# A change to a kernel

A Trainium2 kernel in raw Bass. Each change is traced through the code before it is run; then its result is given, and at the end why.

## The inputs

From the reference program:

~~~python
D_MODEL = 2048
BATCH = 1
SEQ = 256
DEPTH = 1
N_BRANCH = 4
MIX_W = D_MODEL // 4
POOL_GROUPS = 4
POOL_WINDOWS = (2, 4, 8, 16)
POOL_GC = MIX_W // POOL_GROUPS
POOL_OUT = D_MODEL // POOL_GROUPS
CONF_W = MIX_W
CONF_KERNEL = 31
SC_W = MIX_W
SC_KERNEL = 3
FN_GROUPS = 4
FN_GC = MIX_W // FN_GROUPS
OFF_A = 0
OFF_B = OFF_A + MIX_W
OFF_C = OFF_B + 2 * CONF_W
OFF_D = OFF_C + 3 * SC_W
OFF_G = OFF_D + MIX_W
N_IN = OFF_G + N_BRANCH * D_MODEL
N_GROUPS = 4
EXPERTS_PER_GROUP = 8
N_EXPERTS = N_GROUPS * EXPERTS_PER_GROUP
TOP_K = 2
D_EXPERT = D_MODEL // 4
EXPERT_BLOCK = 128
EPS = 1e-6
kernel_name = "hybrid_pool_conformer_shortconv_fnet_hmoe_adaln"
_drawn_inputs = setup_inputs
def setup_inputs(seed: int = 0) -> dict:
    key = jax.random.key(seed)
    ks = iter(jax.random.split(key, 32))
    L, D = DEPTH, D_MODEL
    def nrm(shape, scale):
        return jax.random.normal(next(ks), shape, jnp.float32) * scale
    return {
        "x": nrm((BATCH, SEQ, D), 1.0),
        "c": nrm((BATCH, D), 1.0),
        "ada_w": nrm((L, D, 6 * D), 0.5 * D ** -0.5),
        "ada_b": nrm((L, 6 * D), 0.01),
        "norm1_g": 1.0 + nrm((L, D), 0.02),
        "w_in": nrm((L, D, N_IN), D ** -0.5),
        "pool_w": nrm((L, POOL_GROUPS, POOL_GC, POOL_OUT), POOL_GC ** -0.5),
        "pool_scale": 1.0 + nrm((L, D), 0.02),
        "conf_dw_w": nrm((L, CONF_KERNEL, CONF_W), CONF_KERNEL ** -0.5),
        "conf_dw_b": nrm((L, CONF_W), 0.01),
        "conf_ln_g": 1.0 + nrm((L, CONF_W), 0.02),
        "conf_ln_b": nrm((L, CONF_W), 0.01),
        "conf_w_out": nrm((L, CONF_W, D), CONF_W ** -0.5),
        "sc_conv_w": nrm((L, SC_KERNEL, SC_W), SC_KERNEL ** -0.5),
        "sc_w_out": nrm((L, SC_W, D), SC_W ** -0.5),
        "fnet_w_out": nrm((L, MIX_W, D), MIX_W ** -0.5),
        "w_o": nrm((L, D, D), D ** -0.5),
        "norm2_g": 1.0 + nrm((L, D), 0.02),
        "rg_w": nrm((L, D, N_GROUPS), D ** -0.5),
        "rg_b": nrm((L, N_GROUPS), 0.01),
        "re_w": nrm((L, D, N_EXPERTS), D ** -0.5),
        "re_b": nrm((L, N_EXPERTS), 0.01),
        "exp_w1": nrm((L, N_EXPERTS, D, D_EXPERT), D ** -0.5),
        "exp_w3": nrm((L, N_EXPERTS, D, D_EXPERT), D ** -0.5),
        "exp_w2": nrm((L, N_EXPERTS, D_EXPERT, D), D_EXPERT ** -0.5),
        "final_g": 1.0 + nrm((D,), 0.02),
    }
def setup_inputs(seed=0):
    import zlib
    import numpy as np
    out = dict(_drawn_inputs(seed))
    spreads = {}
    factors = {'pool_scale': 16.62,
     'conf_dw_b': 8.0,
     'conf_ln_g': 21.099,
     'conf_ln_b': 34.809,
     'rg_b': 22.033,
     're_b': 30.777,
     'final_g': 7.459,
     'norm2_g': 4.314}
    for name, (base, spread) in spreads.items():
        noise = np.random.default_rng([zlib.crc32(name.encode()), seed]).standard_normal(out[name].shape)
        drawn = base * np.exp(spread * noise) if base else spread * noise
        out[name] = __import__('jax').numpy.asarray(drawn.astype(out[name].dtype))
    for name, factor in factors.items():
        out[name] = (out[name] * factor).astype(out[name].dtype)
    return out
~~~

## The kernel

This version passes the check below. Parts that the changes do not touch are left out, as marked.

~~~python
from contextlib import ExitStack
# ... lines 2 to 7 stand in the diff
AX_X = mybir.AxisListType.X
P = 128
D = 2048
S = 256
KT = D // P
TT = S // P
MIX = D // 4
MT = MIX // P
N_BRANCH = 4
GROUPS, PER_GROUP = 4, 8
NE = GROUPS * PER_GROUP
F = D // 4
FT = F // P
# ... lines 21 to 23 left out
OFF_A, OFF_B, OFF_C, OFF_D, OFF_G = 0, MIX, 3 * MIX, 6 * MIX, 7 * MIX
SLOT = 4096
N_SLOT = 7
W_SLOTS = 4
BW = 4
ADA_SLOTS = 2
# ... lines 30 to 44 stand in the diff
          exp_w2, final_g, keep_consts, mix_consts, iota_const, out):
    with ExitStack() as ctx:
        def sb(name, shape, dt=F32):
# ... lines 48 to 53 stand in the diff
        r_m = sb("r_m", [P, 4096 + 2048 + 2176 + 2048])
        r_c = sb("r_c", [P, N_MIXC])
        keep = sb("keep", [P, N_KEEP])
        col = sb("col", [P, N_COL])
        mod = sb("mod", [P, 6, KT])
        scale1 = sb("scale1", [P, KT])
        scale2 = sb("scale2", [P, KT])
        ccol = sb("ccol", [P, KT])
        stat = sb("stat", [P, 32])
        def slot(s):
            return ring[:, s, :]
        hT = r_h[:, :].rearrange("p (c t) -> p c t", c=KT)
        x1 = r_h[:, :].rearrange("p (t d) -> p t d", t=TT)
        brT = r_b[:, :].rearrange("p (b c t) -> p b c t", b=N_BRANCH, c=MT)
        xn2 = r_b[:, :].rearrange("p (t d) -> p t d", t=TT)
# ... lines 69 to 77 left out
        diag = r_m[:, 6144:6144 + 2048].rearrange("p (c k) -> p c k", c=KT)
        junk = r_m[:, 6144:6144 + 2048]
        acc = r_m[:, 8320:8320 + 2048]
        iota = r_m[:, 8320:8320 + 512]
        YS = r_m[:, 0:KT * PADDED].rearrange("p (c j) -> p c j", c=KT)
# ... lines 83 to 96 stand in the diff
        crow = ring[0:KT, 0, 384:512]
        lg = sb("lg", [P, TT, 36])
        lrow = sb("lrow", [1, 36])
        ra = sb("ra", [P, TT, 4, PER_GROUP])
        m1 = sb("m1", [P, TT, 4, PER_GROUP])
        m2 = sb("m2", [P, TT, 4, PER_GROUP])
        r8 = sb("r8", [P, TT, 5, PER_GROUP])
# ... lines 104 to 111 stand in the diff
        const_in = sem("const_in")
        mixc_in = sem("mixc_in")
        x_loaded = sem("x_loaded")
        ada_in = [sem(f"ada_in{i}") for i in range(ADA_FIRST)]
        ada2_in = [sem(f"ada2_in{i}") for i in range(ADA_SLOTS)]
# ... lines 117 to 128 left out
        y_done = sem("y_done")
# ... lines 130 to 149 left out
        x1_ready = sem("x1_ready")
        xn2_ready = sem("xn2_ready")
        h2_t = sem("h2_t")
# ... lines 153 to 156 left out
        mask_ready = sem("mask_ready")
        pos_done = sem("pos_done")
        cnt_ready = sem("cnt_ready")
        start_done = sem("start_done")
        table_ready = sem("table_ready")
# ... lines 162 to 179 stand in the diff
        comb_done = sem("comb_done")
        x2_ready = sem("x2_ready")
        sq_done = sem("sq_done")
        fin_ready = sem("fin_ready")
        fg_in = sem("fg_in")
        out_done = sem("out_done")
        acc_step = sem("acc_step")
# ... lines 187 to 192 left out
        out_v = out.rearrange("(t p) d -> p t d", p=P)
        e1_v = exp_w1.rearrange("e (k p) n -> e p k n", p=P)
        e3_v = exp_w3.rearrange("e (k p) n -> e p k n", p=P)
        e2_v = exp_w2.rearrange("e (k p) n -> e p k n", p=P)
# ... lines 197 to 208 left out
        def _(sp):
            def load_ada(v, k, s, done):
                sp.dma_start(slot(s).rearrange("p (k n) -> p k n", k=2),
                             ada_v[:, 2 * k:2 * k + 2, bass.ds(v * D, D)]).then_inc(done, 16)
# ... lines 213 to 216 left out
            sp.dma_start(x_in, x_v).then_inc(x_loaded, 16)
            for n in range(ADA0):
                if n >= ADA_FIRST:
                    sp.wait_ge(acc_step, 2 * (n - ADA_FIRST + 1))
                load_ada(n // 8, n % 8, 3 + n % ADA_FIRST, ada_in[n % ADA_FIRST])
            sp.wait_ge(cols_ready, 2)
            for q in range(G0):
                if q == 3:
                    sp.wait_ge(acc_step, 2 * (13))
                if q >= W_SLOTS:
                    sp.wait_ge(w_used, q - W_SLOTS + 1)
                load_w(q, q % 2, UNIT_COLS[q // 2])
            def gate_loads(g, i):
                for j in range(4):
                    if j == 0 and g is None:
                        sp.wait_ge(acc_step, 2 * (14))
                        sp.dma_start(slot(BW)[:, 0:2048].rearrange("p (q n) -> p q n", q=4),
                                     pool_w.rearrange("q c n -> c q n")).then_inc(bw_in, 16)
                    elif j % 2 == 0 and g is not None:
                        sp.wait_ge(y_done, 4 * g + j)
# ... lines 237 to 239 left out
                    for half in range(2):
                        q = 2 * j + half
                        sp.wait_ge(w_used, G0 + q - W_SLOTS + 1 + 8 * i)
                        load_w(G0 + q, half, OFF_G + j * MIX + i * D)
                    for k in (2 * j, 2 * j + 1):
                        sp.wait_ge(acc_step, 2 * (ADA0 + k - ADA_SLOTS + 1 + 8 * i))
# ... lines 246 to 249 left out
            for n in range(8):
                if n == 2:
                    sp.wait_ge(w_used, 2 * (UNITS))
                    sp.dma_start(x1, x_v).then_inc(x_again, 16)
                if n == 3:
                    sp.wait_ge(mod_ready, 6)
                    sp.dma_start(iota, iota_const).then_inc(iota_in, 16)
                    sp.dma_start(rw[:, :, 0:4], rg_w.rearrange("(k p) n -> p k n", p=P)).then_inc(iota_in, 16)
                    sp.dma_start(rw[:, :, 4:36], re_w.rearrange("(k p) n -> p k n", p=P)).then_inc(iota_in, 16)
# ... lines 259 to 295 stand in the diff
            pe.wait_ge(const_in, 16 * 13)
            nc.tensor.transpose(ps[:, 7, 0:128], prow[:, 0, :], ident)
            nc.tensor.transpose(ps[:, 7, 128:168], prow[0:40, 1, :], ident[0:40, 0:40])
            nc.tensor.transpose(ps[:, 7, 168:168 + CONF_K * MT], prow[0:CONF_K * MT, 2, :],
                                ident[0:CONF_K * MT, 0:CONF_K * MT])
            nc.tensor.transpose(ps[:, 7, 320:336], crow, ident[0:KT, 0:KT]).then_inc(cols_t, 1)
# ... lines 302 to 310 left out
            def sum_ada(n, bank):
                pe.wait_ge(acc_step, 16 * (n + 1))
# ... lines 313 to 409 left out
            with pe.Fori(1, N_BRANCH) as g:
                for j in range(4):
# ... lines 412 to 428 left out
                    last.then_inc(y_done, 1)
# ... lines 430 to 454 left out
            pe.wait_ge(x1_ready, 8)
            for t in range(TT):
                pe.wait_ge(xn2_ready, t + 1)
            for b in range(8):
# ... lines 459 to 462 left out
                last.then_inc(h2_t, 1)
# ... lines 464 to 472 left out
            mall = ra[:, :, :, :].rearrange("p t g e -> p t (g e)")
            mm(ps[:, 1, 0:32], tri, mall[:, 0, :], start=True, stop=True)
            mm(ps[:, 1, 32:64], ones, mall[:, 0, :], start=True, stop=False)
            mm(ps[:, 1, 32:64], tri, mall[:, 1, :], start=False, stop=True)
            mm(ps[0:32, 2, 0:P], mall[:, 0, :], ones, start=True, stop=False)
# ... lines 478 to 535 stand in the diff
                    pe.wait_ge(yT_savedV, 1)
                if i >= 2:
                    pe.wait_ge(yT_savedA, i - 1)
                    pe.wait_ge(yT_savedV, i)
                for k in range(KT):
# ... lines 541 to 556 left out
        def _(act):
            A = nc.scalar.activation
# ... lines 559 to 572 left out
            for dst, src in small:
                act.dma_start(dst, src).then_inc(const_in, 16)
# ... lines 575 to 579 left out
            A(stat[:, 2:4], stat[:, 2:4], ACT.Sqrt).then_inc(root_done, 1)
            act.wait_ge(root_done, 1)
            for t in range(TT):
                A(x_in[:, t, :], x_in[:, t, :], ACT.Copy, scale=stat[:, 2 + t:3 + t]).then_inc(xn_ready, 1)
            for b in range(8):
                act.wait_ge(xT_done, b + 1)
                A(r_h[:, b * 512:(b + 1) * 512], ps[:, b, :], ACT.Copy).then_inc(xT_saved, 1)
# ... lines 587 to 593 left out
            A(tmp[0], ps[:, 0:2, :], ACT.Sigmoid).then_inc(unit_saved, 1)
            act.wait_ge(w_used, 2 * (3))
            act.wait_ge(unit_saved, 2)
            A(tmp[0], ps[:, 0:2, :], ACT.Copy).then_inc(unit_saved, 1)
            act.wait_ge(conv_done, 2)
            act.wait_ge(sc_done, 1)
            A(pq[:, :, 0:S], brT[:, 1, :, :], ACT.Square).then_inc(ln_step, 1)
            act.wait_ge(inv_ready, 2)
            A(tmp[1][:, 0:S], tmp[1][:, 0:S], ACT.Sqrt).then_inc(root_done, 1)
# ... lines 603 to 608 left out
            A(tmp[0], ps[:, 4:6, :], ACT.Copy).then_inc(unit_saved, 1)
            act.wait_ge(w_used, 2 * (7))
            A(tmp[1], ps[:, 0:2, :], ACT.Copy).then_inc(unit_saved, 1)
            for q in range(4):
                act.wait_ge(dft_done, q + 1)
                act.wait_ge(ln_sum, 2)
                A(pq[:, q, :], ps[:, (2, 3, 6, 7)[q], :], ACT.Copy).then_inc(dft_saved, 1)
            act.wait_ge(pool_done, 1)
            A(r_b[:, 0:1024], ps[:, 0:2, :], ACT.Copy).then_inc(pool_ready, 1)
            def gate(done, n, y_before):
                act.wait_ge(w_used, 2 * (done))
                act.wait_ge(y_saved, y_before)
                A(tmp[n % 2], ps[:, u_bank(n):u_bank(n) + 2, :], ACT.Sigmoid).then_inc(unit_saved, 1)
            for j in range(4):
                gate(N_UNIT + j + 1, N_UNIT + j, max(j - 1, 0))
                if j == 0:
                    act.wait_ge(dft_done, 5)
                    A(r_b[:, 3072:4096], ps[:, 2:4, :], ACT.Copy).then_inc(dft_saved, 1)
# ... lines 627 to 631 left out
            A(gt1row, ps[:, 4:8, :], ACT.Copy).then_inc(row_saved, 1)
            for t in range(TT):
                act.wait_ge(x1_ready, 4 * t + 4)
                act.wait_ge(sq_done, 2 + t)
                A(junk, x1[:, t, :], ACT.Square, accum_out=stat[:, 4 + t:5 + t]).then_inc(sq_done, 1)
            for t in range(TT):
                r = stat[:, 6 + t:7 + t]
                act.wait_ge(inv_ready, 3 + t)
# ... lines 640 to 645 stand in the diff
                    A(h2T[:, k, :], tiles(b, 1)[:, k % 2, :], ACT.Identity, bias=mod[:, SH2, k:k + 1],
                      scale=scale2[:, k:k + 1]).then_inc(h2_ready, 1)
            act.wait_ge(r_ask, 1)
# ... lines 649 to 672 stand in the diff
                act.wait_ge(yT_done, i + 1)
                A(yn[:, i, 0:1024], ps[:, b:b + 2, :], ACT.Copy).then_inc(yT_savedA, 1)
            for t in range(TT):
                for n in range(4):
# ... lines 677 to 683 stand in the diff
        @block.vector
        def _(v):
            V = nc.vector
            steps = [0]
            def step(ins):
                steps[0] += 1
                ins.then_inc(chain_v, 1)
                v.wait_ge(chain_v, steps[0])
# ... lines 692 to 697 left out
            V.reciprocal(stat[:, 2:4], stat[:, 2:4]).then_inc(inv_ready, 1)
            def ada_chunk(s, k, first):
                w = slot(s).rearrange("p (k n) -> p k n", k=2)
                for i in range(2):
                    kk = 2 * k + i
# ... lines 703 to 708 left out
            for n in range(ADA0):
# ... lines 710 to 712 left out
                for i, ins in enumerate(ada_chunk(3 + n % ADA_FIRST, n % 8, n % 8 == 0)):
                    ins.then_inc(acc_step, 1)
                    v.wait_ge(acc_step, 2 * n + i + 1)
                if n % 8 == 7:
                    m = n // 8
                    v.wait_ge(summed, m + 1)
                    V.tensor_tensor(mod[:, m, :], ps[:, 2, 0:KT], col[:, C_ADA + m * KT:C_ADA + (m + 1) * KT],
                                    ALU.add).then_inc(mod_ready, 1)
            v.wait_ge(mod_ready, 2)
            V.scalar_tensor_tensor(out=scale1[:, :], in0=mod[:, SC1, :], scalar=1.0, in1=col[:, C_N1:C_N1 + KT],
                                   op0=ALU.add, op1=ALU.mult).then_inc(cols_ready, 1)
            V.memset(r_m[:, 6144:6144 + MT * (S + CONF_K - 1) + MT * (S + SC_K - 1)], 0.0).then_inc(cols_ready, 1)
# ... lines 725 to 728 left out
            v.sem_inc(unit_saved, 1)
# ... lines 730 to 767 left out
            V.tensor_tensor(brT[:, 1, :, :], brT[:, 1, :, :], mrow.unsqueeze(1).broadcast_to([P, MT, S]),
                            ALU.subtract).then_inc(conv_done, 1)
            v.wait_ge(w_used, 2 * (5))
            V.tensor_tensor(brT[:, 2, :, :], tiles(0), z, ALU.mult).then_inc(unit_saved, 1)
            v.wait_ge(ln_sum, 2)
            step(V.tensor_scalar(mrow, ps[:, y_bank(4), 0:S], 1.0 / MIX, EPS, ALU.mult, ALU.add))
            v.sem_inc(ln_step, 1)
            V.reciprocal(mrow, mrow).then_inc(inv_ready, 1)
            v.wait_ge(root_done, 2)
            V.tensor_tensor(brT[:, 1, :, :], brT[:, 1, :, :], mrow.unsqueeze(1).broadcast_to([P, MT, S]),
                            ALU.mult).then_inc(conv_done, 1)
            def ada_two(i, j):
                for k in (2 * j, 2 * j + 1):
# ... lines 781 to 783 left out
                    for a, ins in enumerate(ada_chunk(5 + k % 2, k, k == 0)):
                        ins.then_inc(acc_step, 1)
                        v.wait_ge(acc_step, 2 * ADA0 + 2 * k + a + 1 + 16 * i)
            for j in range(4):
                n = N_UNIT + j
                ada_two(0, j)
                v.wait_ge(y_done, j + 1)
# ... lines 791 to 796 left out
            with v.Fori(1, N_BRANCH) as g:
                v.wait_ge(summed, 2 + g)
                V.tensor_tensor(mod[:, bass.ds(g + 1, 1), :].rearrange("p a k -> p (a k)"), ps[:, y_bank(N_UNIT), 0:KT],
                                col[:, bass.ds(C_ADA + (g + 1) * KT, KT)], ALU.add).then_inc(mod_ready, 1)
                for j in range(4):
                    n = N_UNIT + j
                    ada_two(g, j)
                    v.wait_ge(y_done, 4 * g + j + 1)
                    v.wait_ge(unit_saved, n + 1 + 4 * g)
                    gy = tmp[n % 2]
                    V.tensor_tensor(gy, ps[:, y_bank(n):y_bank(n) + 2, :].rearrange("p b n -> p (b n)"), gy,
                                    ALU.mult).then_inc(merge_step, 1)
# ... lines 809 to 811 left out
                    V.tensor_tensor(m, m, gy, ALU.add).then_inc(y_saved, 1)
            v.wait_ge(mod_ready, 5)
            v.wait_ge(dft_done, 5)
            V.tensor_tensor(diag, ident.unsqueeze(1).broadcast_to([P, KT, P]),
                            mod[:, GT1, :].unsqueeze(2).broadcast_to([P, KT, P]), ALU.mult).then_inc(diag_ready, 1)
            v.wait_ge(summed, 6)
            V.tensor_tensor(mod[:, GT2, :], ps[:, 2, 0:KT], col[:, C_ADA + GT2 * KT:C_ADA + (GT2 + 1) * KT],
                            ALU.add).then_inc(mod_ready, 1)
            step(V.scalar_tensor_tensor(out=scale2[:, :], in0=mod[:, SC2, :], scalar=1.0, in1=col[:, C_N2:C_N2 + KT],
                                        op0=ALU.add, op1=ALU.mult))
            v.wait_ge(x_again, 16)
            v.wait_ge(row_saved, 1)
            for t in range(TT):
                for n in range(4):
# ... lines 826 to 833 stand in the diff
                V.reciprocal(stat[:, 6 + t:7 + t], stat[:, 6 + t:7 + t]).then_inc(inv_ready, 1)
            for b in range(1, 8, 2):
                v.wait_ge(h2_t, b + 1)
                for k in (2 * b, 2 * b + 1):
                    V.tensor_scalar(h2T[:, k, :], tiles(b, 1)[:, k % 2, :], scale2[:, k:k + 1], mod[:, SH2, k:k + 1],
                                    ALU.mult, ALU.add).then_inc(h2_ready, 1)
# ... lines 840 to 849 left out
            V.tensor_tensor(r8[:, :, 0, 0:4], lg[:, :, 0:4], b8(rs[:, 0, :], 4), ALU.subtract).then_inc(r_ask, 1)
# ... lines 851 to 870 left out
            v.sem_inc(r_ask, 1)
# ... lines 872 to 877 left out
            flat = "p t g e -> p (t g e)"
            V.tensor_tensor(ra[:, :, :, :].rearrange(flat), m1[:, :, :, :].rearrange(flat),
                            m2[:, :, :, :].rearrange(flat), ALU.add).then_inc(mask_ready, 1)
# ... lines 881 to 887 left out
            step(V.tensor_scalar(ct[:, 1, :], ct[:, 0, :], float(NWIN), 1.0, ALU.is_gt, ALU.add))
            for w in range(2, MAXWIN):
                ins = V.scalar_tensor_tensor(out=ct[:, 1, :], in0=ct[:, 0, :], scalar=float(w * NWIN), in1=ct[:, 1, :],
                                             op0=ALU.is_gt, op1=ALU.add)
                if w < MAXWIN - 1:
# ... lines 893 to 899 stand in the diff
            for m, r in ((m1, 13), (m2, 14)):
# ... lines 901 to 916 stand in the diff
                step(V.scalar_tensor_tensor(out=sel[:, t, 0:PAIRS], in0=iota, scalar=rs[:, 14, t:t + 1],
# ... lines 918 to 961 stand in the diff
                b = 4 * (i % 2) + 2
                v.wait_ge(yT_done, i + 1)
                V.tensor_copy(yn[:, i, 1024:2048], ps[:, b:b + 2, :].rearrange("p b n -> p (b n)")).then_inc(yT_savedV, 1)
# ... lines 965 to 972 stand in the diff
                r = stat[:, 16 + t:17 + t]
                step(V.tensor_reduce(r, stat[:, 8 + 4 * t:12 + 4 * t], AX_X, ALU.add))
                step(V.tensor_scalar(r, r, 1.0 / D, EPS, ALU.mult, ALU.add))
# ... lines 976 to 982 stand in the diff
    keep = np.zeros((P, N_KEEP), np.float32)
    keep[:, 0:128] = np.eye(P)
# ... lines 985 to 990 stand in the diff
        left = w // 2
        lo, hi = np.clip(t - left, 0, S), np.clip(t + w - left, 0, S)
        inside = (t[:, None] >= lo[None, :]) & (t[:, None] < hi[None, :])
        pool[:, q, :] = inside / (hi - lo)[None, :] - np.eye(S)
    a = 2 * np.pi * (np.outer(t, t) % S) / S
# ... lines 996 to 1029 left out
~~~

## The check

Each version is built for the chip and then run in the instruction-level simulator with its race detector on. The run must end, and the outputs must be finite and agree with the reference within bounds. A version can fail by a data race, a semaphore race, a deadlock, NaN or inf, wrong values, a read of memory that it has not written, or a refusal by the build. The simulator fills memory that was never written with NaN and refuses most reads of bytes that still belong to an earlier tile.

## Change 1, to the kernel above

~~~diff
--- before.py
+++ after.py
@@ -2,6 +2,8 @@
 import concourse.bass as bass
 from concourse import mybir
 F32 = mybir.dt.float32
+F32R = mybir.dt.float32r
+BF16 = mybir.dt.bfloat16
 I32 = mybir.dt.int32
 ALU = mybir.AluOpType
 ACT = mybir.ActivationFunctionType
@@ -30,15 +32,20 @@
 ADA_FIRST = 4
 NWIN = 64
 MAXWIN = S // NWIN
+PIECES = 16
+RING2 = 4
 PAIRS = S * 2
 PADDED = PAIRS + NWIN
+MAXPASS = NE + (PAIRS - 1) // (NWIN + 1)
+NPT = MAXPASS + 1
 C_N1, C_ADA, C_N2 = 0, 16, 112
 C_PS, C_DWB, C_LNG, C_LNB, C_SCW = 128, 144, 148, 152, 156
 C_DW = 168
 N_COL = C_DW + CONF_K * MT
 SH1, SC1, GT1, SH2, SC2, GT2 = range(6)
 K_ID, K_ONE, K_TRI, K_IO8 = 0, 128, 256, 384
-N_KEEP = 400
+K_II, K_IDX, K_PASS = 400, 464, 465
+N_KEEP = K_PASS + MAXPASS
 N_MIXC = 1024 * 3 + 256
 def build(nc, x, c, ada_w, ada_b, norm1_g, w_in, pool_w, pool_scale, conf_dw_w, conf_dw_b, conf_ln_g,
           conf_ln_b, branch_w, sc_conv_w, w_o, norm2_g, rg_w, rg_b, re_w, re_b, exp_w1, exp_w3,
@@ -48,6 +55,7 @@
             return ctx.enter_context(nc.sbuf_tensor(name, shape, dt))
         def sem(name):
             return ctx.enter_context(nc.semaphore(name))
+        base = (nc.sbuf_base + 31) // 32 * 32
         ring = sb("ring", [P, N_SLOT, SLOT])
         r_h = sb("r_h", [P, KT * S])
         r_b = sb("r_b", [P, KT * S])
@@ -83,14 +91,28 @@
         e0 = KT * PADDED
         rw = r_m[:, e0:e0 + KT * 36].rearrange("p (c n) -> p c n", c=KT)
         silu_sb = r_m[:, e0 + 576:e0 + 832]
-        hid = r_m[:, e0 + 832:e0 + 1088].rearrange("p (f n) -> p f n", f=FT)
         pool_c = r_c[:, 0:2048].rearrange("p (s q t) -> p s q t", s=TT, q=4)
         dftp = r_c[:, 2048:3072].rearrange("p (s n) -> p s n", s=TT)
         dftc = r_c[:, 3072:3328]
-        sel = r_c[:, 0:TT * PADDED].rearrange("p (t j) -> p t j", t=TT)
-        wT = r_c[:, 1152:2176].rearrange("p (i t) -> p i t", i=4)
-        xe = r_c[:, 2176:3200].rearrange("p (c n) -> p c n", c=KT)
-        sel_e = r_c[:, 3200:3328].rearrange("p (t n) -> p t n", t=TT)
+        def at(name, shape, dt, offset):
+            return nc.alloc_sbuf_tensor_at(name, shape, dt, offset=base + offset)
+        def chunk(s):
+            return ring[:, s // 2, (s % 2) * 2048:(s % 2 + 1) * 2048]
+        w_hi = at("w_hi", [P, 2, 1024], F32R, 65536)
+        w_lo = at("w_lo", [P, 2, 1024], F32R, 73728)
+        xe = at("xe", [P, KT, 2 * NWIN], F32R, 81920)
+        xparts = at("xparts", [P, 3, TT, D], BF16, 90112)
+        sel = r_c[:, 0:576].bitcast(BF16).rearrange("p (t j) -> p t j", t=TT)
+        sel_e = r_c[:, 576:640].bitcast(BF16).rearrange("p (t n) -> p t n", t=TT)
+        wT = r_c[:, 640:1664].rearrange("p (i t) -> p i t", i=4)
+        hid = r_c[:, 1664:2176].rearrange("p (f n) -> p f n", f=FT)
+        xs = r_c[:, 2176:3200].rearrange("p (c n) -> p c n", c=KT)
+        h_sb = [r_b[:, 0:512], r_b[:, 512:1024]]
+        selw = r_b[:, 1024:3072]
+        fgrow = r_b[:, 2048:4096]
+        squares = r_b[:, 0:2048]
+        remain = r_b
+        ii = keep[:, K_II:K_II + 64]
         ident, ones, tri = keep[:, 0:128], keep[:, 128:256], keep[:, 256:384]
         io8 = keep[:, 384:400].rearrange("p (t e) -> p t e", t=TT)
         prow = ring[:, 0, 0:384].rearrange("p (a b) -> p a b", a=3)
@@ -104,8 +126,11 @@
         rs = sb("rs", [P, 16, TT])
         ct = sb("ct", [32, 2, P])
         st = sb("st", [P, 3, NE])
-        tab = sb("tab", [1, 4, NE], I32)
-        wtab = sb("wtab", [1, (MAXWIN - 1) * NE], I32)
+        etab = sb("etab", [1, NPT], I32)
+        otab = sb("otab", [1, NPT + 1], I32)
+        ntab = sb("ntab", [1, 1], I32)
+        ec = sb("ec", [32, 16])
+        eh = sb("eh", [32, 3, MAXPASS])
         ps = ctx.enter_context(nc.psum_tensor("ps", [P, 8, 512], F32))
         def tiles(b, n=2):
             return ps[:, b:b + n, :].rearrange("p b (h t) -> p (b h) t", t=S)
@@ -162,18 +187,30 @@
         selw_ready = sem("selw_ready")
         selw_t = sem("selw_t")
         wT_ready = sem("wT_ready")
-        exp_in = [sem(f"exp_in{i}") for i in range(6)]
-        exp_free = [sem(f"exp_free{i}") for i in range(6)]
+        w13_in = [sem(f"w13_in{i}") for i in range(RING2)]
+        w2_in = [sem(f"w2_in{i}") for i in range(RING2)]
+        hi_done = sem("hi_done")
+        lo_done = sem("lo_done")
+        piece_used = sem("piece_used")
+        w2_used = sem("w2_used")
         sel_ready = sem("sel_ready")
         gathered = sem("gathered")
-        xe_mul = sem("xe_mul")
+        xe_step = sem("xe_step")
+        xs_ready = sem("xs_ready")
+        xhi_done = sem("xhi_done")
         xe_ready = sem("xe_ready")
-        h1_done = sem("h1_done")
-        h3_done = sem("h3_done")
+        h1_saved = sem("h1_saved")
+        h3_saved = sem("h3_saved")
+        t1_done = sem("t1_done")
+        t3_done = sem("t3_done")
         silu_done = sem("silu_done")
         hid_ready = sem("hid_ready")
-        ye_done = sem("ye_done")
         ye_saved = sem("ye_saved")
+        parts_sub = sem("parts_sub")
+        parts_act = sem("parts_act")
+        col_done = sem("col_done")
+        pass_hot = sem("pass_hot")
+        pass_done = sem("pass_done")
         yT_done = sem("yT_done")
         yT_savedA = sem("yT_savedA")
         yT_savedV = sem("yT_savedV")
@@ -259,37 +296,56 @@
                 sp.wait_ge(w_used, WO0 + n - W_SLOTS + 1)
                 sp.dma_start(slot((WO0 + n) % W_SLOTS).rearrange("p (k n) -> p k n", k=2),
                              wo_v[:, 2 * n:2 * n + 2, :]).then_inc(w_in_sem[(WO0 + n) % W_SLOTS], 16)
-            def load_expert(e, s):
-                if s < 4:
-                    src = (e1_v, e3_v)[s // 2][bass.ds(e, 1), :, 8 * (s % 2):8 * (s % 2) + 8, :]
-                    dst = slot(s).rearrange("p (k n) -> p k n", k=8)
-                else:
-                    src = e2_v[bass.ds(e, 1), :, 2 * (s - 4):2 * (s - 4) + 2, :]
-                    dst = slot(s).rearrange("p (k n) -> p k n", k=2)
-                sp.dma_start(dst, src.rearrange("e p k n -> (e p) k n")).then_inc(exp_in[s], 16)
-            for s in (4, 5, 2, 3, 0, 1):
-                if s == 4:
-                    sp.wait_ge(y_done, 16)
-                elif s == 5:
-                    sp.wait_ge(acc_step, 2 * (6 * 8))
-                elif s == 1:
+            def load_w13(e, c, p):
+                src = (e1_v, e3_v)[c // 4][bass.ds(e, 1), :, 4 * (c % 4):4 * (c % 4) + 4, :]
+                sp.dma_start(chunk(c % 4).rearrange("p (k n) -> p k n", k=4), src.rearrange("e p k n -> (e p) k n")
+                             ).then_inc(w13_in[c % 4], 16)
+            def load_w2(e, j):
+                src = e2_v[bass.ds(e, 1), :, j, :]
+                sp.dma_start(chunk(4 + j), src.rearrange("e p n -> (e p) n")).then_inc(w2_in[j], 16)
+            for s in (2, 3, 0, 1):
+                if s == 1:
                     sp.wait_ge(wo_done, 8)
                 else:
                     sp.wait_ge(w_used, WO0 + 5 + (s - 2) % 4)
-                load_expert(0, s)
-            with sp.Fori(1, NE) as e:
-                for s in range(6):
-                    sp.wait_ge(exp_free[s], e)
-                    load_expert(e, s)
-            sp.dma_start(slot(6)[:, 0:D], final_g.rearrange("(o d) -> o d", o=1).broadcast_to([P, D])
-                         ).then_inc(fg_in, 16)
+                for h in range(2):
+                    if s < 2:
+                        load_w13(0, 2 * s + h, 0)
+                    else:
+                        load_w2(0, 2 * (s - 2) + h)
+            sp.wait_ge(table_ready, 1)
+            n_pass = sp.value_load(ntab[0:1, 0:1], min_val=NE, max_val=MAXPASS)
+            with sp.Fori(0, MAXPASS) as p:
+                with sp.If(p < n_pass):
+                    e = sp.value_load(etab[0:1, bass.ds(p, 1)], min_val=0, max_val=NE - 1)
+                    with sp.If(p > 0):
+                        for c in range(4):
+                            sp.wait_ge(lo_done, 16 * p + 2 * c + 2)
+                            load_w13(e, c, p)
+                    for c in range(4, 8):
+                        sp.wait_ge(lo_done, 16 * p + 2 * c + 2)
+                        load_w13(e, c, p)
+                    with sp.If(p > 0):
+                        for j in range(4):
+                            sp.wait_ge(w2_used, 4 * p + j + 1)
+                            load_w2(e, j)
+            sp.wait_ge(selw_t, 1)
+            sp.dma_start(fgrow, final_g.rearrange("(o d) -> o d", o=1).broadcast_to([P, D])).then_inc(fg_in, 16)
             for t in range(TT):
                 sp.wait_ge(fin_ready, t + 1)
-                sp.dma_start(out_v[:, t, :], slot(2 + t // 2)[:, (t % 2) * D:(t % 2 + 1) * D]).then_inc(out_done, 16)
+                sp.dma_start(out_v[:, t, :], slot(2)[:, t * D:(t + 1) * D]).then_inc(out_done, 16)
             sp.wait_ge(out_done, 32)
         @block.gpsimd
         def _(pool):
             pool.dma_start(r_c[:, :], mix_consts).then_inc(mixc_in, 16)
+            flat = "p t d -> p (t d)"
+            for i in range(2):
+                pool.wait_ge(parts_act, i + 1)
+                dst = remain[:, :] if i == 0 else xparts[:, 2, :, :].rearrange(flat)
+                if i == 0:
+                    pool.wait_ge(h2_t, 8)
+                nc.gpsimd.tensor_tensor(dst, r_b[:, :], xparts[:, i, :, :].rearrange(flat),
+                                        ALU.subtract).then_inc(parts_sub, 1)
         @block.tensor
         def _(pe):
             mm = nc.tensor.matmul
@@ -478,58 +534,63 @@
             mm(ps[0:32, 2, 0:P], mall[:, 1, :], ones, start=False, stop=True).then_inc(pos_done, 1)
             pe.wait_ge(cnt_ready, 1)
             mm(ps[:, 3, 0:32], ct[:, 0, :], tri[0:32, 0:32], start=True, stop=True)
-            mm(ps[:, 3, 32:64], ct[:, 1, :], tri[0:32, 0:32], start=True, stop=True)
-            mm(ps[:, 3, 64:96], ct[:, 1, :], ident[0:32, 0:32], start=True, stop=True).then_inc(start_done, 1)
+            mm(ps[0:32, 3, 32:33], tri[0:32, 0:32], ct[:, 0, 0:1], start=True, stop=True)
+            mm(ps[0:32, 3, 33:34], tri[0:32, 0:32], ct[:, 1, 0:1], start=True, stop=True).then_inc(start_done, 1)
+            pe.wait_ge(pass_hot, 1)
+            mm(ps[0:1, 2, 0:MAXPASS], keep[0:32, K_IDX:K_IDX + 1], eh[:, 0, :], start=True, stop=True)
+            mm(ps[0:1, 2, 64:64 + MAXPASS], ones[0:32, 0:1], eh[:, 1, :], start=True, stop=True)
+            mm(ps[0:1, 2, 128:129], ones[0:32, 0:1], ct[:, 1, 0:1], start=True, stop=True).then_inc(pass_done, 1)
             pe.wait_ge(selw_ready, 1)
             for i in range(4):
                 for t in range(TT):
                     last = nc.tensor.transpose(tiles(4)[:, i, t * P:(t + 1) * P],
-                                               slot(6)[:, t * PAIRS + i * P:t * PAIRS + (i + 1) * P], ident)
+                                               selw[:, t * PAIRS + i * P:t * PAIRS + (i + 1) * P], ident)
             last.then_inc(selw_t, 1)
             pe.wait_ge(wT_ready, 1)
             gat = ps[:, 0:2, :].rearrange("p b (c n) -> p (b c) n", n=NWIN)
-            ye = ps[:, 4:6, :].rearrange("p b (c n) -> p (b c) n", n=NWIN)
-            def expert_pass(e, p, free):
-                pe.wait_ge(sel_ready, p + 1)
+            ye = ps[:, 4:8, :].rearrange("p b (c n) -> p (b c) n", n=P)
+            def gather():
                 for k in range(KT):
                     for t in range(TT):
-                        last = mm(gat[:, k, :], xn2[:, t, k * P:(k + 1) * P], sel_e[:, t, :],
-                                  start=(t == 0), stop=(t == TT - 1))
+                        for i in range(3):
+                            last = mm(gat[:, k, :], xparts[:, i, t, k * P:(k + 1) * P], sel_e[:, t, :],
+                                      start=(t == 0 and i == 0), stop=(t == TT - 1 and i == 2))
                 last.then_inc(gathered, 1)
-                pe.wait_ge(xe_ready, p + 1)
-                for s in range(4):
-                    pe.wait_ge(exp_in[s], 16 * e + 16)
-                    w = slot(s).rearrange("p (k n) -> p k n", k=8)
-                    for kk in range(8):
-                        k = 8 * (s % 2) + kk
-                        for f in range(FT):
-                            last = mm(ps[:, 2 + s // 2, f * NWIN:(f + 1) * NWIN], w[:, kk, f * P:(f + 1) * P],
-                                      xe[:, k, :], start=(k == 0 and f == 0), stop=(k == KT - 1),
-                                      skip_group_check=True)
-                    if s % 2:
-                        last.then_inc((h1_done, h3_done)[s // 2], 1)
-                    elif free:
-                        last.then_inc(exp_free[s], 1)
-                pe.wait_ge(hid_ready, p + 1)
-                for s in (4, 5):
-                    pe.wait_ge(exp_in[s], 16 * e + 16)
-                    w = slot(s).rearrange("p (k n) -> p k n", k=2)
-                    for kk in range(2):
-                        k = 2 * (s - 4) + kk
+            def turn(m):
+                pe.wait_ge((h1_saved, h3_saved)[m], p + 1)
+                for f in range(FT):
+                    last = mm(ps[:, 2 + m, f * NWIN:(f + 1) * NWIN], h_sb[m][:, f * P:(f + 1) * P], ii,
+                              start=True, stop=True)
+                last.then_inc((t1_done, t3_done)[m], 1)
+            pe.sem_inc(piece_used, 2)
+            pe.sem_inc(w2_used, 4)
+            pe.wait_ge(sel_ready, 1)
+            pe.wait_ge(parts_sub, 2)
+            gather()
+            n_pass = pe.value_load(ntab[0:1, 0:1], min_val=NE, max_val=MAXPASS)
+            with pe.Fori(0, MAXPASS) as p:
+                with pe.If(p < n_pass):
+                    pe.wait_ge(xe_ready, p + 1)
+                    for i in range(PIECES):
+                        pe.wait_ge(lo_done, 16 * p + i + 1 + 8)
+                        for kk in range(2):
+                            k = 2 * (i % 8) + kk
+                            for part in (w_hi, w_lo):
+                                last = mm(ps[:, 2 + i // 8, :], xe[:, k, :], part[:, i % 2, kk * F:(kk + 1) * F],
+                                          start=(k == 0 and part is w_hi), stop=(k == KT - 1 and part is w_lo))
+                        last.then_inc(piece_used, 1)
+                        if i == 11:
+                            turn(0)
+                    pe.wait_ge(sel_ready, p + 2)
+                    gather()
+                    turn(1)
+                    pe.wait_ge(hid_ready, p + 1)
+                    for j in range(4):
+                        pe.wait_ge(w2_in[j], 16 * p + 16)
                         for m in range(KT):
-                            last = mm(ye[:, m, :], w[:, kk, m * P:(m + 1) * P], hid[:, k, :],
-                                      start=(k == 0 and m % 8 == 0), stop=(k == FT - 1), skip_group_check=True)
-                    if s == 4 and free:
-                        last.then_inc(exp_free[s], 1)
-                last.then_inc(ye_done, 1)
-            pe.wait_ge(table_ready, 1)
-            with pe.Fori(0, NE) as e:
-                base = pe.value_load(tab[0:1, 2, bass.ds(e, 1)], min_val=0, max_val=48)
-                more = pe.value_load(tab[0:1, 3, bass.ds(e, 1)], min_val=0, max_val=MAXWIN - 1)
-                with pe.Fori(0, MAXWIN - 1) as w:
-                    with pe.If(more > w):
-                        expert_pass(e, base + w, False)
-                expert_pass(e, base + more, True)
+                            last = mm(ye[:, m, :], chunk(4 + j)[:, m * P:(m + 1) * P], hid[:, j, :],
+                                      start=(j == 0 and m % 4 == 0), stop=(j == FT - 1), skip_group_check=True)
+                        last.then_inc(w2_used, 1)
             for i in range(4):
                 b = 4 * (i % 2)
                 if i == 0:
@@ -640,6 +701,9 @@
                 A(r, r, ACT.Sqrt).then_inc(root_done, 1)
                 act.wait_ge(root_done, 3 + t)
                 A(xn2[:, t, :], x1[:, t, :], ACT.Copy, scale=stat[:, 6 + t:7 + t]).then_inc(xn2_ready, 1)
+            act.wait_ge(xn2_ready, 2)
+            act.wait_ge(x1_ready, 8)
+            A(xparts[:, 0, :, :], xn2, ACT.Copy).then_inc(parts_act, 1)
             for b in range(0, 8, 2):
                 act.wait_ge(h2_t, b + 1)
                 for k in (2 * b, 2 * b + 1):
@@ -649,24 +713,34 @@
             A(r8[:, :, 1, 0:4], r8[:, :, 0, 0:4], ACT.Exp).then_inc(r_exp, 1)
             act.wait_ge(r_ask, 2)
             A(rs[:, 8, :], rs[:, 7, :], ACT.Exp).then_inc(r_exp, 1)
+            act.wait_ge(parts_sub, 1)
+            A(xparts[:, 1, :, :].rearrange("p t d -> p (t d)"), remain[:, :], ACT.Copy).then_inc(parts_act, 1)
+            act.wait_ge(table_ready, 1)
+            A(sel_e, sel[:, :, 0:NWIN], ACT.Copy).then_inc(sel_ready, 1)
+            act.wait_ge(xs_ready, 1)
+            A(xe[:, :, 0:NWIN], xs, ACT.Copy).then_inc(xhi_done, 1)
             act.wait_ge(selw_t, 1)
             A(wT[:, :, :], tiles(4), ACT.Copy).then_inc(wT_ready, 1)
-            def expert_pass(p, off, free):
-                A(sel_e[:, :, :], sel[:, :, bass.ds(off, NWIN)], ACT.Copy).then_inc(sel_ready, 1)
-                act.wait_ge(h1_done, p + 1)
-                if free:
-                    act.sem_inc(exp_free[1], 1)
-                A(silu_sb, ps[:, 2, 0:FT * NWIN], ACT.Silu).then_inc(silu_done, 1)
-            act.wait_ge(table_ready, 1)
-            with act.Fori(0, NE) as e:
-                last_off = act.value_load(tab[0:1, 1, bass.ds(e, 1)], min_val=0, max_val=PAIRS)
-                base = act.value_load(tab[0:1, 2, bass.ds(e, 1)], min_val=0, max_val=48)
-                more = act.value_load(tab[0:1, 3, bass.ds(e, 1)], min_val=0, max_val=MAXWIN - 1)
-                with act.Fori(0, MAXWIN - 1) as w:
-                    with act.If(more > w):
-                        off = act.value_load(wtab[0:1, bass.ds(w * NE + e, 1)], min_val=0, max_val=PAIRS)
-                        expert_pass(base + w, off, False)
-                expert_pass(base + more, last_off, True)
+            n_pass = act.value_load(ntab[0:1, 0:1], min_val=NE, max_val=MAXPASS)
+            with act.Fori(0, MAXPASS) as p:
+                with act.If(p < n_pass):
+                    off = act.value_load(otab[0:1, bass.ds(p + 2, 1)], min_val=0, max_val=PAIRS)
+                    act.wait_ge(gathered, p + 1)
+                    A(sel_e, sel[:, :, bass.ds(off, NWIN)], ACT.Copy).then_inc(sel_ready, 1)
+                    for i in range(PIECES):
+                        if i == 10:
+                            act.wait_ge(piece_used, 16 * p + 8 + 2)
+                            A(h_sb[0], ps[:, 2, :], ACT.Copy).then_inc(h1_saved, 1)
+                        if i == 14:
+                            act.wait_ge(t1_done, p + 1)
+                            A(silu_sb, ps[:, 2, 0:FT * NWIN], ACT.Silu).then_inc(silu_done, 1)
+                        if i % 2 == 0:
+                            act.wait_ge(w13_in[i // 2 % 4], 32 * p + 16 * (i // 8) + 16)
+                        act.wait_ge(piece_used, 16 * p + i + 1)
+                        A(w_hi[:, i % 2, :], chunk(i // 2 % 4)[:, (i % 2) * 1024:(i % 2 + 1) * 1024], ACT.Copy
+                          ).then_inc(hi_done, 1)
+                    act.wait_ge(xs_ready, p + 2)
+                    A(xe[:, :, 0:NWIN], xs, ACT.Copy).then_inc(xhi_done, 1)
             yn = ring[:, 0:2, :].rearrange("p s (i d) -> p (s i) d", d=D)
             for i in range(4):
                 b = 4 * (i % 2)
@@ -677,7 +751,7 @@
                     act.wait_ge(x2_ready, 4 * t + n + 1)
                     if t:
                         act.wait_ge(sq_done, 4 + n + 1)
-                    A(slot(4)[:, n * MIX:(n + 1) * MIX], x1[:, t, n * MIX:(n + 1) * MIX], ACT.Square,
+                    A(squares[:, n * MIX:(n + 1) * MIX], x1[:, t, n * MIX:(n + 1) * MIX], ACT.Square,
                       accum_out=stat[:, 8 + 4 * t + n:9 + 4 * t + n]).then_inc(sq_done, 1)
                 act.wait_ge(inv_ready, 5 + t)
                 A(stat[:, 16 + t:17 + t], stat[:, 16 + t:17 + t], ACT.Sqrt).then_inc(root_done, 1)
@@ -826,8 +900,8 @@
                     v.wait_ge(wo_done, 4 * t + n + 1)
                     prod = slot(6)[:, (n % 2) * MIX:(n % 2 + 1) * MIX]
                     step(V.tensor_tensor(prod, ps[:, 4 * t + n, :], gt1row[:, n * MIX:(n + 1) * MIX], ALU.mult))
-                    xs = x1[:, t, n * MIX:(n + 1) * MIX]
-                    V.tensor_tensor(xs, xs, prod, ALU.add).then_inc(x1_ready, 1)
+                    x1n = x1[:, t, n * MIX:(n + 1) * MIX]
+                    V.tensor_tensor(x1n, x1n, prod, ALU.add).then_inc(x1_ready, 1)
             for t in range(TT):
                 v.wait_ge(sq_done, 3 + t)
                 step(V.tensor_scalar(stat[:, 6 + t:7 + t], stat[:, 4 + t:5 + t], 1.0 / D, EPS, ALU.mult, ALU.add))
@@ -893,7 +967,23 @@
                     step(ins)
             ins.then_inc(cnt_ready, 1)
             v.wait_ge(start_done, 1)
-            step(V.tensor_copy(st[:, :, :], ps[:, 3, 0:96].rearrange("p (a e) -> p a e", a=3)))
+            v.wait_ge(cnt_ready, 1)
+            step(V.tensor_copy(st[:, 0, :], ps[:, 3, 0:32]))
+            step(V.tensor_copy(ec[:, 0:2], ps[0:32, 3, 32:34]))
+            passes = keep[0:32, K_PASS:K_PASS + MAXPASS]
+            for w in range(MAXWIN):
+                step(V.tensor_scalar(ec[:, 2:3], ec[:, 1:2], float(w), None, ALU.add))
+                step(V.tensor_scalar(ec[:, 3:4], ct[:, 1, 0:1], float(w), None, ALU.is_gt))
+                step(V.tensor_scalar(ec[:, 4:5], ec[:, 0:1], float(w * NWIN), None, ALU.add))
+                hot = eh[:, 2, :] if w else eh[:, 0, :]
+                step(V.tensor_scalar(hot, passes, ec[:, 2:3], ec[:, 3:4], ALU.is_equal, ALU.mult))
+                if w == 0:
+                    step(V.tensor_scalar(eh[:, 1, :], hot, ec[:, 4:5], None, ALU.mult))
+                else:
+                    step(V.scalar_tensor_tensor(out=eh[:, 1, :], in0=hot, scalar=ec[:, 4:5], in1=eh[:, 1, :],
+                                                op0=ALU.mult, op1=ALU.add))
+                    step(V.tensor_tensor(eh[:, 0, :], eh[:, 0, :], hot, ALU.add))
+            v.sem_inc(pass_hot, 1)
             mall = ra[:, :, :, :].rearrange("p t g e -> p t (g e)")
             for t in range(TT):
                 step(V.tensor_tensor(mall[:, t, :], ps[:, 1, t * 32:(t + 1) * 32], st[:, 0, :], ALU.add))
@@ -901,16 +991,12 @@
                 mm_ = m[:, :, :, :].rearrange("p t g e -> p t (g e)")
                 step(V.tensor_tensor(mm_, mm_, mall, ALU.mult))
                 step(V.tensor_reduce(rs[:, r, :], mm_, AX_X, ALU.add))
-            trow = lg[0:1, 0, 0:32]
-            for w in range(MAXWIN - 1):
-                step(V.tensor_scalar(wtab[0:1, w * NE:(w + 1) * NE], st[0:1, 0, :], float(w * NWIN), float(PAIRS),
-                                     ALU.add, ALU.min))
-            step(V.tensor_copy(tab[0:1, 2, :], st[0:1, 1, :]))
-            step(V.tensor_scalar(st[0:1, 2, :], st[0:1, 2, :], -1.0, None, ALU.add))
-            step(V.tensor_copy(tab[0:1, 3, :], st[0:1, 2, :]))
-            step(V.scalar_tensor_tensor(out=trow, in0=st[0:1, 2, :], scalar=float(NWIN), in1=st[0:1, 0, :],
-                                        op0=ALU.mult, op1=ALU.add))
-            step(V.tensor_copy(tab[0:1, 1, :], trow))
+            step(V.memset(otab[:, :], 0))
+            step(V.memset(etab[:, :], 0))
+            v.wait_ge(pass_done, 1)
+            step(V.tensor_copy(etab[0:1, 0:MAXPASS], ps[0:1, 2, 0:MAXPASS]))
+            step(V.tensor_copy(otab[0:1, 1:1 + MAXPASS], ps[0:1, 2, 64:64 + MAXPASS]))
+            step(V.tensor_copy(ntab[:, :], ps[0:1, 2, 128:129]))
             v.wait_ge(iota_in, 48)
             for t in range(TT):
                 step(V.tensor_scalar(sel[:, t, 0:PAIRS], iota, rs[:, 13, t:t + 1], None, ALU.is_equal))
@@ -918,44 +1004,57 @@
                                             in1=sel[:, t, 0:PAIRS], op0=ALU.is_equal, op1=ALU.add))
             step(V.memset(sel[:, :, PAIRS:PADDED], 0.0))
             v.sem_inc(table_ready, 1)
-            for t in range(TT):
-                sw = slot(6)[:, t * PAIRS:(t + 1) * PAIRS]
-                sw2 = slot(6)[:, (2 + t) * PAIRS:(3 + t) * PAIRS]
+            v.wait_ge(parts_act, 2)
+            v.wait_ge(parts_sub, 2)
+            for t in range(TT):
+                sw = selw[:, t * PAIRS:(t + 1) * PAIRS]
+                sw2 = selw[:, (2 + t) * PAIRS:(3 + t) * PAIRS]
                 step(V.tensor_scalar(sw, iota, rs[:, 13, t:t + 1], rs[:, 11, t:t + 1], ALU.is_equal, ALU.mult))
                 step(V.tensor_scalar(sw2, iota, rs[:, 14, t:t + 1], rs[:, 12, t:t + 1], ALU.is_equal, ALU.mult))
                 step(V.tensor_tensor(sw, sw, sw2, ALU.add))
             v.sem_inc(selw_ready, 1)
             gat = ps[:, 0:2, :].rearrange("p b (c n) -> p (b c) n", n=NWIN)
-            ye = ps[:, 4:6, :].rearrange("p b (c n) -> p (b c) n", n=NWIN)
+            ye = ps[:, 4:8, :].rearrange("p b (c n) -> p (b c) n", n=P)[:, :, 0:NWIN]
             def wide(ap):
                 return ap.unsqueeze(2).broadcast_to([P, KT, NWIN])
-            def expert_pass(p, off, free):
-                v.wait_ge(gathered, p + 1)
-                V.tensor_tensor(xe, gat, wide(scale2[:, :]), ALU.mult).then_inc(xe_mul, 1)
-                v.wait_ge(xe_mul, p + 1)
-                V.tensor_tensor(xe, xe, wide(mod[:, SH2, :]), ALU.add).then_inc(xe_ready, 1)
-                v.wait_ge(silu_done, p + 1)
-                v.wait_ge(h3_done, p + 1)
-                if free:
-                    v.sem_inc(exp_free[3], 1)
-                V.tensor_tensor(hid.rearrange("p f n -> p (f n)"), silu_sb, ps[:, 3, 0:FT * NWIN],
-                                ALU.mult).then_inc(hid_ready, 1)
-                v.wait_ge(ye_done, p + 1)
-                if free:
-                    v.sem_inc(exp_free[5], 1)
+            def tokens(n):
+                v.wait_ge(gathered, n)
+                V.tensor_tensor(xs, gat, wide(scale2[:, :]), ALU.mult).then_inc(xe_step, 1)
+                v.wait_ge(xe_step, n)
+                V.tensor_tensor(xs, xs, wide(mod[:, SH2, :]), ALU.add).then_inc(xs_ready, 1)
+                v.wait_ge(xhi_done, n)
+                V.tensor_tensor(xe[:, :, NWIN:2 * NWIN], xs, xe[:, :, 0:NWIN].bitcast(F32), ALU.subtract
+                                ).then_inc(xe_ready, 1)
+            def save_output(off):
                 V.tensor_tensor(YS[:, :, bass.ds(off, NWIN)], ye, wide(mod[:, GT2, :]), ALU.mult).then_inc(ye_saved, 1)
             v.wait_ge(h2_ready, 16)
-            with v.Fori(0, NE) as e:
-                last_off = v.value_load(tab[0:1, 1, bass.ds(e, 1)], min_val=0, max_val=PAIRS)
-                base = v.value_load(tab[0:1, 2, bass.ds(e, 1)], min_val=0, max_val=48)
-                more = v.value_load(tab[0:1, 3, bass.ds(e, 1)], min_val=0, max_val=MAXWIN - 1)
-                with v.Fori(0, MAXWIN - 1) as w:
-                    with v.If(more > w):
-                        off = v.value_load(wtab[0:1, bass.ds(w * NE + e, 1)], min_val=0, max_val=PAIRS)
-                        expert_pass(base + w, off, False)
-                expert_pass(base + more, last_off, True)
-                v.wait_ge(ye_saved, base + more + 1)
-            step(V.memset(stat[:, 25:26], 0.0))
+            step(V.memset(hid, 0.0))
+            v.sem_inc(lo_done, 8)
+            tokens(1)
+            n_pass = v.value_load(ntab[0:1, 0:1], min_val=NE, max_val=MAXPASS)
+            with v.Fori(0, MAXPASS) as p:
+                with v.If(p < n_pass):
+                    for i in range(PIECES):
+                        if i == 2:
+                            with v.If(p > 0):
+                                off = v.value_load(otab[0:1, bass.ds(p, 1)], min_val=0, max_val=PAIRS)
+                                v.wait_ge(w2_used, 4 * p + 4)
+                                save_output(off)
+                        v.wait_ge(hi_done, 16 * p + i + 1)
+                        V.tensor_tensor(w_lo[:, i % 2, :], chunk(i // 2 % 4)[:, (i % 2) * 1024:(i % 2 + 1) * 1024],
+                                        w_hi[:, i % 2, :].bitcast(F32), ALU.subtract).then_inc(lo_done, 1)
+                    v.wait_ge(piece_used, 16 * p + 16 + 2)
+                    V.tensor_copy(h_sb[1], ps[:, 3, :]).then_inc(h3_saved, 1)
+                    v.wait_ge(silu_done, p + 1)
+                    v.wait_ge(t3_done, p + 1)
+                    V.tensor_tensor(hid[:, :, 0:NWIN], silu_sb.rearrange("p (f n) -> p f n", f=FT),
+                                    ps[:, 3, 0:FT * NWIN].rearrange("p (f n) -> p f n", f=FT), ALU.mult
+                                    ).then_inc(hid_ready, 1)
+                    tokens(p + 2)
+            last_off = v.value_load(otab[0:1, bass.ds(n_pass, 1)], min_val=0, max_val=PAIRS)
+            v.wait_ge(w2_used, 4 * n_pass + 4)
+            save_output(last_off)
+            v.wait_ge(ye_saved, n_pass)
             v.sem_inc(yT_savedV, 1)
             yn = ring[:, 0:2, :].rearrange("p s (i d) -> p (s i) d", d=D)
             for i in range(4):
@@ -965,8 +1064,8 @@
             for t in range(TT):
                 for n in range(4):
                     v.wait_ge(comb_done, 4 * t + n + 1)
-                    xs = x1[:, t, n * MIX:(n + 1) * MIX]
-                    V.tensor_tensor(xs, xs, ps[:, 4 * t + n, :], ALU.add).then_inc(x2_ready, 1)
+                    x1n = x1[:, t, n * MIX:(n + 1) * MIX]
+                    V.tensor_tensor(x1n, x1n, ps[:, 4 * t + n, :], ALU.add).then_inc(x2_ready, 1)
             v.wait_ge(fg_in, 16)
             for t in range(TT):
                 v.wait_ge(sq_done, 4 + 4 * (t + 1))
@@ -976,7 +1075,7 @@
                 V.reciprocal(r, r).then_inc(inv_ready, 1)
                 v.wait_ge(root_done, 5 + t)
                 V.scalar_tensor_tensor(out=slot(2)[:, t * D:(t + 1) * D], in0=x1[:, t, :], scalar=r,
-                                       in1=slot(6)[:, 0:D], op0=ALU.mult, op1=ALU.mult).then_inc(fin_ready, 1)
+                                       in1=fgrow, op0=ALU.mult, op1=ALU.mult).then_inc(fin_ready, 1)
 def constants():
     import numpy as np
     i = np.arange(P)
@@ -985,6 +1084,9 @@
     keep[:, 128:256] = 1.0
     keep[:, 256:384] = i[:, None] < i[None, :]
     keep[:, 384:400] = np.tile(np.arange(8), 2)
+    keep[:, K_II:K_II + 64] = i[:, None] % 64 == np.arange(64)
+    keep[:, K_IDX] = i
+    keep[:, K_PASS:] = np.arange(MAXPASS)
     t = np.arange(S)
     pool = np.zeros((S, 4, S))
     for q, w in enumerate(POOL_WINDOWS):
~~~

### Trace

1. Inventory, in diff order.
- Header: F32R, BF16; PIECES 16, RING2 4, MAXPASS = 32 + 511//65 = 39, NPT 40; new keep columns.
- SBUF: `base` is taken before `ring`. w_hi, w_lo, xe and xparts are placed over ring slots 4 to 6. sel, sel_e, wT, hid and xs are carved from r_c. h_sb, selw, fgrow, squares and remain are carved from r_b.
- Semaphores: w13_in, w2_in, hi_done, lo_done, piece_used, w2_used, xe_step, xs_ready, xhi_done, h1/h3_saved, t1/t3_done, parts_*, pass_*.
- SP: expert loads in chunks, passes under `If(p < n_pass)`; fgrow load.
- Pool: two subtractions.
- PE: pass tables in banks 2 and 3, selw transposes, gather (banks 0, 1), pieces (2, 3), ye (4 to 7).
- ACT: part copies, sel_e, xe, wT, weight rounding.
- DVE: pass tables, selw, tokens, low parts, hid, YS.
- Constants: ii, index column, pass row.

2. Do the overlays fit? A slot is 16384 bytes, so slot 4 starts at 65536. w_hi is 8192 bytes (to 73728), w_lo ends at 81920, xe is 16·128·4 = 8192 (to 90112), and xparts is 3·2·2048·2 = 24576 (to 114688). That is exactly the ring's end. In r_c, sel takes 576 words for 1152 bf16, sel_e 64 words for 128 bf16, wT 1024, hid 512, xs 1024, ending at 3200 of 3328. These sizes agree.

3. Are the three parts ordered? ACT writes xparts 0 after `xn2_ready` 2 and `x1_ready` 8, so prod in slot 6 is finished with. Pool waits `parts_act` 1 and `h2_t` 8 before overwriting r_b, so the PE transposes of xn2 have completed. ACT waits `parts_sub` 1, writes xparts 1 and gives `parts_act` 2; Pool then reads remain and writes xparts 2. DVE waits both counts at 2 before writing selw in r_b. The Trainium skill's GPSIMD engine page warns that Pool cores are not ordered against each other across partitions; here each partition reads only itself, and the ACT round trip lies between. This chain closes.

4. Pass tables. PE writes bank 3 and gives start_done; DVE copies st and ec, builds eh, and `v.sem_inc(pass_hot, 1)` follows a chained step. PE writes bank 2 partition 0 and gives pass_done; DVE waits that before etab, otab and ntab. The memsets cover otab entry 0 and the tail, so nothing unwritten is read by value_load. DVE then builds sel and increments table_ready. These waits run forward only.

5. SP counts. DVE credits lo_done with 8. At p = 0, c = 4 SP waits 10, which is pieces 0 and 1 finished, so chunk 0 is free. At p = 1, c = 0 it waits 18, pieces 8 and 9 of pass 0; c = 3 waits 24, all sixteen pieces. w2 at p = 1, j = 0 waits 5 against a credit of 4 plus one use. ACT's wait on w13_in is 32p + 16 or 32p + 32, matching two loads per chunk slot per pass. The counts agree.

6. PE and ACT inside a pass. ACT at piece 10 waits `16 * p + 8 + 2`, which with the credit of 2 is pieces 0 to 7, then saves bank 2. PE does turn(0) after piece 11; ACT reaches piece 14 after hi 13, which needs only piece 11. No cycle exists inside the loop. Bank 2 is next started after hid_ready, hence after silu. ye uses `start` at j = 0, m % 4 = 0, once per 2 KiB bank, which suits the zero-region rule of the skill's PSUM page.

7. The entry to the loop: who starts whom? PE, in order, has:
`pe.wait_ge(selw_ready, 1)`, eight transposes with `last.then_inc(selw_t, 1)`, then the kept line `pe.wait_ge(wT_ready, 1)`. Only afterwards come `pe.wait_ge(sel_ready, 1)`, `pe.wait_ge(parts_sub, 2)` and the first `gather()`, whose last matmul gives `gathered` 1.

ACT, in order, has: `act.wait_ge(table_ready, 1)`, the copy into sel_e giving sel_ready 1, then `act.wait_ge(xs_ready, 1)`, the xe copy giving xhi_done, and only then `act.wait_ge(selw_t, 1)` and the wT copy with `.then_inc(wT_ready, 1)`.

DVE's `tokens(1)` has `v.wait_ge(gathered, n)` first, then xs and `.then_inc(xs_ready, 1)`.

8. Can any of the three move? With values: selw_ready = 1, selw_t = 1, sel_ready = 1, wT_ready = 0, gathered = 0, xs_ready = 0. PE stands at wT_ready ≥ 1. That increment belongs to the ACT copy after ACT's wait xs_ready ≥ 1. xs_ready comes from DVE after gathered ≥ 1. gathered comes from the PE gather behind the wT_ready wait. The cycle is PE → ACT → DVE → PE.

9. Is there a credit that breaks it? The printed credits are piece_used 2, w2_used 4 on PE and lo_done 8 on DVE; none touches wT_ready, xs_ready or gathered. xs_ready is a new semaphore whose only printed increment is in `tokens`; gathered is incremented only in `gather`. Left-out lines could in principle hold another wT_ready increment, but the printed ACT copy is its producer. Each engine's stream is followed in order, and a wait holds what stands behind it. The cycle does not depend on timing.

10. Does anything fail before this point? SP's early loads of expert 0 go to chunks 0 to 7 in slots 0 to 3, behind w_used and wo_done waits. wT is written to r_c 640:1664, apart from sel and sel_e. The selw transposes go to banks 4 and 5, while ACT's sel_e copy touches SBUF only. F32R operands pair F32R with F32R in the piece matmuls, bf16 pairs with bf16 in the gather, and Pool's operands are all in SBUF. No earlier fault appears on the printed lines.

11. Weighing. The overlays, the pass counts and the part chain hold. The three-engine cycle at wT_ready, xs_ready and gathered is met on every schedule, before the first expert pass. The forecast is a run that stops there with PE, ACT and DVE all waiting, and SP waiting behind them on lo_done.

Verdict before the run: it deadlocks (chance of passing: 3 in 100).

### Result

The version deadlocked.

~~~text
DeadlockException: Deadlock detected!
simulate(): machine quiescent with 10 timeline(s) still parked — deadlock:
  Core 0: DVE waits for PE, PE waits for ACT, ACT waits for DVE.
  The program has branches, so an instruction said to be still to come may never run.
  Core 0: DVE is stuck at I-3737 (TensorTensor, kernel.py:1022): gathered (Sem173) is 0 and must be >= 1. PE I-2099 (Matmult, kernel.py:556) would add 1, but comes 98 instructions after I-2000, where PE is stuck; 1 more instruction would add to it.
  Core 0: PE is stuck at I-2000 (EventSemaphore, just before kernel.py:556): wT_ready (Sem159) is 0 and must be >= 1. ACT I-2714 (Activation, kernel.py:723) would add 1, but comes 1 instruction after I-2712, where ACT is stuck.
  Core 0: ACT is stuck at I-2712 (Activation, kernel.py:721): xs_ready (Sem175) is 0 and must be >= 1. DVE I-3739 (TensorTensor, kernel.py:1024) would add 1, but comes 1 instruction after I-3737, where DVE is stuck; 1 more instruction would add to it.
  Core 0: PL is stuck at I-3948 (EventSemaphore, just after kernel.py:347): barrier_Pool_Activation_PE_DVE_SP_gather (Sem96) is 0 and must be >= 4. ACT I-3939 (Drain,
~~~

## Trying a fix

Step 8 found this cycle. In the message DVE lacks gathered (0, needs 1), PE lacks wT_ready (0, needs 1) and ACT lacks xs_ready (0, needs 1). Moving the wT copy ahead of ACT's xs_ready wait breaks it and keeps PE's guard on banks 4 and 5.

~~~diff
--- before.py
+++ after.py
@@ -718,8 +718,8 @@
             act.wait_ge(table_ready, 1)
             A(sel_e, sel[:, :, 0:NWIN], ACT.Copy).then_inc(sel_ready, 1)
+            act.wait_ge(selw_t, 1)
+            A(wT[:, :, :], tiles(4), ACT.Copy).then_inc(wT_ready, 1)
             act.wait_ge(xs_ready, 1)
             A(xe[:, :, 0:NWIN], xs, ACT.Copy).then_inc(xhi_done, 1)
-            act.wait_ge(selw_t, 1)
-            A(wT[:, :, :], tiles(4), ACT.Copy).then_inc(wT_ready, 1)
             n_pass = act.value_load(ntab[0:1, 0:1], min_val=NE, max_val=MAXPASS)
             with act.Fori(0, MAXPASS) as p:
~~~

ACT now needs only selw_t, which PE gives from selw_ready alone, so wT_ready lets PE gather, DVE gives xs_ready and ACT copies xe. No count or address changes, and wT stays clear of xs and sel_e. The pass loop's counts recount without a cycle. The remaining risk is a race or wrong value in the pass loop or its tail, which this deadlock kept from running. Chance of passing: 77 in 100.

The patched version passed the check.

The run confirms the new order on ACT: the deadlock is gone and the pass loop and its tail pass the check; the patched version was not run on a chip. The patch cures the fault. It gives up no printed overlap, since PE's first `gather()` already stood behind `wT_ready`. Moving only PE's `wT_ready` wait behind that `gather()`, still ahead of `ye`, is another place, untested.

## Why change 1 failed

The rule comes from the code. An engine's instructions behind an unmet wait cannot supply what another engine needs to meet it.

In the passing kernel the same PE lines were safe: ACT waited only `selw_t` before copying wT and entered its expert loop afterwards.

A chip would hang as well (not run): the Trainium skill's page "Debugging Trainium Hangs" lists an unsatisfiable set of semaphore waits as a cause.

The trace in hindsight. The forecast of a deadlock was right, by the real cause. Steps 7 and 8 decided it, and they hold.

Step 9 names three credits. Other bare increments are printed, such as those to `pass_hot`, `table_ready`, `selw_ready` and `yT_savedV`, but none of them is to `wT_ready`, `xs_ready` or `gathered`, so none feeds the ring.

The layout ends (114688 bytes, 3200 words), MAXPASS 39 and the waits 10, 18, 24 and 5 agree with the code, and the patched version passed with all of them unchanged.

Step 9 left open another `wT_ready` increment in unprinted lines; the result shows the value 0 at the stop, so none had come.

To carry over. When a change puts a wait on another engine ahead of an existing instruction on one queue, follow that wait back through its producers and check whether any of them stands behind a wait for the instruction that was pushed back.
